# A change to a kernel

A Trainium2 kernel in raw Bass. Each change is traced through the code before it is run; then its result is given, and at the end why.

## The inputs

From the reference program:

~~~python
D_MODEL = 1024
BATCH = 1
SEQ = 256
DEPTH = 2
CTX_LEN = 256
GRID_W = 64
N_MOD = 9
D_FF = 2816
NORM_EPS = 1e-6
ATT_HEADS = 8
ATT_KV_HEADS = 2
ATT_GROUP = ATT_HEADS // ATT_KV_HEADS
ATT_HD = 128
WINDOW = 128
ATT_BLOCK = 128
ROPE_THETA = 10000.0
ML_HEADS = 4
ML_HD = 256
ML_CHUNK = 64
GDN_HEADS = 8
GDN_HD = 128
GDN_CHUNK = 64
CONV_K = 5
N_BRANCH = 3
ATT_Q_W = ATT_HEADS * ATT_HD
ATT_KV_W = ATT_KV_HEADS * ATT_HD
ML_W = ML_HEADS * ML_HD
GDN_W = GDN_HEADS * GDN_HD
IN_SPLITS = (ATT_Q_W, ATT_KV_W, ATT_KV_W, ML_W, ML_W, ML_W, ML_W, 2 * ML_HEADS, 2 * ML_HEADS,
             GDN_W, GDN_W, GDN_W, GDN_W, 2 * GDN_HEADS, 2 * GDN_HEADS, N_BRANCH * D_MODEL)
N_IN = ATT_Q_W + 2 * ATT_KV_W + 4 * ML_W + 4 * ML_HEADS + 4 * GDN_W + 4 * GDN_HEADS + N_BRANCH * D_MODEL
CTX_OUTPUT_ONLY_PARTS = (0, 3, 6, 9, 12, 15)
kernel_name = 'hybrid_gated_parallel_mixer_dit_trunk'
~~~

The reference program's inputs, by name, type and shape:

~~~text
x: float32 [1, 256, 1024]
c: float32 [1, 1024]
ctx: float32 [1, 256, 1024]
c_ctx: float32 [1024]
w_ada: float32 [2, 1024, 9216]
b_ada: float32 [2, 9216]
norm_w: float32 [2, 3, 1024]
ffn_w_gate: float32 [2, 2, 1024, 2816]
ffn_w_up: float32 [2, 2, 1024, 2816]
ffn_w_down: float32 [2, 2, 2816, 1024]
w_in: float32 [2, 1024, 12848]
attn_qk_norm: float32 [2, 2, 128]
attn_sink: float32 [2, 8]
ml_i_bias: float32 [2, 2, 4]
ml_f_bias: float32 [2, 2, 4]
ml_norm_w: float32 [2, 4, 256]
gdn_conv_w: float32 [2, 3, 5, 1024]
gdn_a_log: float32 [2, 2, 8]
gdn_dt_bias: float32 [2, 2, 8]
gdn_norm_w: float32 [2, 128]
w_branch: float32 [2, 3, 1024, 1024]
w_out: float32 [2, 1024, 1024]
~~~

## The kernel

This version passes the check below. Parts that the changes do not touch are left out, as marked.

~~~python
from contextlib import contextmanager
import numpy as np
import concourse.bass as bass
from concourse import mybir
F32 = mybir.dt.float32
F32R = mybir.dt.float32r
BF16 = mybir.dt.bfloat16
ALU = mybir.AluOpType
ACT = mybir.ActivationFunctionType
AX = mybir.AxisListType
P = 128
DEPTH, D, DFF, NMOD = 2, 1024, 2816, 9
KT = D // P
FT = DFF // P
CTX, SEQ = 256, 256
T = CTX + SEQ
NB = T // P
HALVES = ((0, CTX), (CTX, T))
EPS = 1e-6
FAR = 1e30
AH, AKV, AG = 8, 2, 4
MH, MT = 4, 2
GH = 8
# ... lines 24 to 31 left out
S_COND = DEPTH * S_LAYER
S_ALL = S_COND + 16
C_ID, C_ONE, C_ROT, C_COS, C_SIN, C_WIN, C_MIN, C_LEV = 0, 128, 256, 384, 640, 896, 1408, 1664
# ... lines 35 to 42 stand in the diff
        self.sem, self.per, self.times, self.credit = sem, per, times, credit
    def n(self, run, turn, j):
        return turn * self.per + (run * self.times * self.per + j + 1 + self.credit)
class Chain:
    def __init__(self, eng, sem):
        self.eng, self.sem, self.count, self.turn = eng, sem, 0, None
    def __call__(self, ins):
        ins.then_inc(self.sem, 1)
        self.count += 1
        self.eng.wait_ge(self.sem, self.count if self.turn is None else self.turn + self.count)
    @contextmanager
    def turns(self, start, end, per):
        base = self.count
        with self.eng.Fori(start, end) as i:
            self.turn = (i - start) * per
            yield i
        assert self.count == base + per, (self.count - base, per)
        self.turn = None
# ... lines 61 to 69 left out
def weight_jobs(w_gates, w_gate, w_up, w_down, w_in, w_branch, w_out):
    jobs = {}
    for step in STEPS:
# ... lines 73 to 79 left out
        elif kind == "gates":
            jobs[step] = [Job(1, [(w_gates[l], 0, KT, P * j, 0) for j in range(2)])]
        elif kind == "gdn":
            jobs[step] = [Job(GH, [(w_in[l], 0, KT, OFF[c], P) for c in (9, 10, 11, 12)])]
        elif kind == "mlstm":
            jobs[step] = [Job(MH, [(w_in[l], 0, KT, OFF[c] + P * t, MT * P) for c in (3, 4, 5, 6) for t in range(MT)])]
        elif kind == "attn":
            jobs[step] = [Job(1, [(w_in[l], 0, KT, OFF[1] + P * g, 0), (w_in[l], 0, KT, OFF[2] + P * g, 0)]
                              + [(w_in[l], 0, KT, OFF[0] + P * (AG * g + q), 0) for q in range(AG)])
                          for g in range(AKV)]
        elif kind == "merge":
            units = []
            for j in range(2):
                units += [(w_in[l], 0, KT, OFF[15] + p * D + P * j, 2 * P), (w_branch[l, p], 0, KT, P * j, 2 * P)]
            jobs[step] = [Job(KT // 2, units)]
        elif kind == "out":
# ... lines 96 to 99 left out
def trunk_kernel(nc, tokens, smalls, consts, levels, w_ada, w_gates, w_gate, w_up, w_down, w_in, w_branch,
# ... lines 101 to 104 left out
    def place(name, shape, dt, where=None):
        size = int(np.prod(shape[1:])) * (2 if dt == BF16 else 4)
        where = at if where is None else where
        where[0] = (where[0] + 31) // 32 * 32
        t = nc.alloc_sbuf_tensor_at(name, shape, dt, offset=where[0])
        where[0] += size
        assert where[0] <= top, (name, where[0], top)
        return t
# ... lines 113 to 118 left out
    con = place("con", [P, C_ALL], F32)
    lev = place("lev", [P, M_ALL], BF16)
    sml = place("sml", [P, S_ALL], F32)
# ... lines 122 to 127 stand in the diff
    a = [arena]
    wide = [place(f"wide{j}", [P, KT, 512], F32, a) for j in range(2)]
    lev_f = place("lev_f", [P, M_ALL], F32, a)
    a = [arena]
    sq = place("sq", [P, KT, T], F32, a)
    rms = place("rms", [P, T], F32, a)
# ... lines 134 to 159 left out
    padded = place("padded", [P, 3, 2, CTX + 2 * PAD], F32, a)
    conv = place("conv", [P, 3, T], F32, a)
# ... lines 162 to 183 left out
    m_qkv = place("m_qkv", [P, 3, MT, T], F32, a)
    m_gate = place("m_gate", [P, MT, T], F32, a)
    m_vtok = place("m_vtok", [P, NB, MT * P], F32, a)
    m_w = place("m_w", [P, NB, T], F32, a)
    m_den = place("m_den", [P, T], F32, a)
    m_floor = place("m_floor", [P, T], F32, a)
    m_h = place("m_h", [P, MT, T], F32, a)
    m_tmp = place("m_tmp", [P, MT, T], F32, a)
    m_pick = place("m_pick", [P, 2, P], F32, a)
    m_wn = place("m_wn", [P, MT], F32, a)
    m_col = place("m_col", [P, 2, NB], F32, a)
# ... lines 195 to 200 stand in the diff
    t_pt = place("t_pt", [P, 2, NB, AG * P], F32, a)
    t_o = place("t_o", [P, AG, P], F32, a)
    t_col = place("t_col", [P, 3, 6], F32, a)
# ... lines 204 to 207 left out
    bank = [nc.alloc_psum_tensor(f"bank{i}", [P, 512], F32) for i in range(8)]
# ... lines 209 to 215 left out
    unit_done = nc.alloc_semaphore("unit_done")
# ... lines 217 to 219 left out
    mod_done = event("mod_done", 1, 1)
    dve_step, pool_turn, sp_turn = (nc.alloc_semaphore(n) for n in ("dve_step", "pool_turn", "sp_turn"))
    sq_done = event("sq_done", KT, 1)
    ss_done = event("ss_done", 1, 1)
    rvar_done = event("rvar_done", 1, 1)
    rms_done = event("rms_done", 1, 1)
# ... lines 226 to 241 left out
    qk_ss = event("qk_ss", 2, GH)
    qk_var = event("qk_var", 2, GH)
    qk_rms = event("qk_rms", 2, GH)
# ... lines 245 to 276 left out
    o_ss = event("o_ss", 1, GH)
    o_var = event("o_var", 1, GH)
    o_rms = event("o_rms", 1, GH)
    head_done = event("head_done", 1, GH, credit=1)
    m_filled = event("m_filled", 8, MH, credit=8)
    m_vt = event("m_vt", MT, MH)
    m_vt_ready = event("m_vt_ready", MT, MH, credit=MT)
# ... lines 284 to 293 left out
    m_ss = event("m_ss", 1, MH)
    m_var = event("m_var", 1, MH)
    m_rms = event("m_rms", 1, MH)
    m_head = event("m_head", 1, MH, credit=1)
    NU = 2 + AG
    t_filled = event("t_filled", NU, AKV, credit=NU)
    t_sqd = event("t_sqd", NU - 1, AKV)
    t_ss = event("t_ss", NU - 1, AKV)
    t_var = event("t_var", NU - 1, AKV)
    t_rms = event("t_rms", NU - 1, AKV)
    t_normed = event("t_normed", NU - 1, AKV)
    t_turned = event("t_turned", NU - 1, AKV)
    t_roped = event("t_roped", NU - 1, AKV)
    t_vt = event("t_vt", 1, AKV)
    t_vt_ready = event("t_vt_ready", 1, AKV)
    NQ = NB * AG
# ... lines 310 to 325 left out
    def n_first(l):
        return AG * b_first(l)
# ... lines 328 to 338 left out
    def reach(d, sb):
# ... lines 340 to 343 left out
        else:
            lo = 0 if t0 < CTX else CTX
            spans += [(lo, t0, False)] if lo < t0 else []
            spans += [(CTX, T, False)] if t0 < CTX else []
# ... lines 348 to 370 left out
    def _(sp):
# ... lines 372 to 383 left out
        def load(u, turn_units, i, unit):
# ... lines 385 to 389 left out
            src = w[row:row + P * kn, bass.ds(i * step + col, P)] if not isinstance(i, int) else \
                w[row:row + P * kn, i * step + col:i * step + col + P]
            sp.dma_start(raw[:, u % 4, 0:kn * P].rearrange("p (k n) -> p k n", k=kn),
                         src.rearrange("(k p) n -> p k n", p=P)).then_inc(raw_landed[u % 4], 16)
# ... lines 394 to 405 left out
        sp.wait_ge(stream_ready.sem, stream_ready.n(len([s for s in STEPS if s[0] == "norm"]) - 1, 0, KT - 1))
        sp.dma_start(out.rearrange("(k p) t -> p k t", p=P),
                     H[:, :].rearrange("p (k t) -> p k t", k=KT)[:, :, CTX:T]).then_inc(out_done, 16)
# ... lines 409 to 460 left out
    def _(pe):
        mm = nc.tensor.matmul
        def unit(u, i, m, kn, dst, hi, lo, start=True, stop=True, ready=None):
# ... lines 464 to 489 left out
        def norm(l, j):
# ... lines 491 to 494 left out
            last.then_inc(ss_done.sem, 1)
# ... lines 496 to 515 left out
        def gates(step, l):
# ... lines 517 to 522 left out
            for b in range(NB):
                last = nc.tensor.transpose(bank[2][:, P * b:P * b + P], gate_a[:, P * b:P * b + P], ident)
            last.then_inc(gate_pe.sem, 1)
            for b in range(NB):
                last = nc.tensor.transpose(bank[3][:, P * b:P * b + P], rows_m[:, P * b:P * b + P], ident)
            last.then_inc(gate_pe.sem, 1)
        def gdn_head(l, h, u0):
# ... lines 530 to 532 left out
            for j in range(4):
                if j == 0:
                    pe.wait_ge(conv_filled.sem, conv_filled.n(l, h, -1))
                elif j == 1:
# ... lines 537 to 541 left out
            for j in range(2):
                pe.wait_ge(qk_sq.sem, qk_sq.n(l, h, j))
                mm(bank[2 + j][:, :], ones, conv[:, j, :], start=True, stop=True).then_inc(qk_ss.sem, 1)
            for d in range(2):
                pe.wait_ge(pick_ready.sem, pick_ready.n(l, h, d))
                mm(bank[4 + 2 * d][:, :], pick[:, d, :], rows_m[:, :], start=True,
                   stop=True).then_inc(gam_row.sem, 1)
            pe.wait_ge(qk_var.sem, qk_var.n(l, h, 1))
            pe.wait_ge(conv_silu.sem, conv_silu.n(l, h, 2))
            for b in range(NB):
                last = nc.tensor.transpose(bank[2][:, blocks(b)], v_t[:, blocks(b)], ident)
            last.then_inc(tok_t.sem, 1)
            pe.wait_ge(qk_ready.sem, qk_ready.n(l, h, 1))
            for b in range(NB):
                last = nc.tensor.transpose(bank[3][:, blocks(b)], k_t[:, blocks(b)], ident)
            last.then_inc(tok_t.sem, 1)
            for j, x in enumerate((k_t, q_t)):
                pe.wait_ge(tok_ready.sem, tok_ready.n(l, h, j))
                for b in range(NB):
                    last = mm(bank[2 + j][:, blocks(b)], k_t[:, blocks(b)], x[:, blocks(b)], start=True, stop=True)
                last.then_inc(kk_done.sem, 1)
            for d in range(2):
                pe.wait_ge(l_ready.sem, l_ready.n(l, h, d))
                for b in range(NB):
                    last = nc.tensor.transpose(bank[5 + 2 * d][:, blocks(b)], prod[:, d, b, :], ident)
                last.then_inc(l_turned.sem, 1)
            for d in range(2):
                pe.wait_ge(inv0_ready.sem, inv0_ready.n(l, h, d))
                for b in range(NB):
                    last = nc.tensor.transpose(bank[4 + 2 * d][:, blocks(b)], inv[:, d, b, :], ident)
                last.then_inc(inv0_turned.sem, 1)
            for v in range(NL):
                for d in range(2):
# ... lines 575 to 580 left out
                    for b in range(NB):
                        last = mm(bank[4 + 2 * d][:, blocks(b)], decay[:, d, b, :], inv_t[:, d, b, :],
                                  start=True, stop=True)
                    last.then_inc(prod_done.sem, 1)
                for d in range(2):
                    j = 2 * v + d
                    pe.wait_ge(prod_ready.sem, prod_ready.n(l, h, j))
                    for b in range(NB):
                        last = mm(bank[5 + 2 * d][:, blocks(b)], inv[:, d, b, :], prod[:, d, b, :],
                                  start=True, stop=True)
                    if v < NL - 1:
                        for b in range(NB):
                            last = mm(bank[4 + 2 * d][:, blocks(b)], prod[:, d, b, :], inv[:, d, b, :],
                                      start=True, stop=True)
                    last.then_inc(corr_done.sem, 1)
            for i in range(NB):
                for d in range(2):
# ... lines 598 to 601 left out
                    elif i > 0:
                        pe.wait_ge(state_ready.sem, state_ready.n(l, h, 2 * (i - 1) + d))
                        mm(bank[4 + 2 * d][:, 0:P], k_t[:, blocks(b)], state[:, d, :], start=True,
                           stop=True).then_inc(ks_done.sem, 1)
                for d in range(2):
                    b = scan_order(d)[i]
                    if i > 0:
                        mm(bank[5 + 2 * d][:, blocks(b)], state[:, d, :], q_dec[:, d, b, :], start=True, stop=False)
                    pe.wait_ge(resid_ready.sem, resid_ready.n(l, h, 2 * i + d))
                    mm(bank[4 + 2 * d][:, P:2 * P], inv_t[:, d, b, :], resid[:, d, :], start=True,
                       stop=True).then_inc(v_new_done.sem, 1)
                for d in range(2):
                    b = scan_order(d)[i]
                    pe.wait_ge(v_new_ready.sem, v_new_ready.n(l, h, 2 * i + d))
                    if i < NB - 1:
                        mm(bank[4 + 2 * d][:, 2 * P:3 * P], k_end[:, d, b, :], v_new[:, d, :], start=True,
                           stop=True).then_inc(ds_done.sem, 1)
                    last = mm(bank[5 + 2 * d][:, blocks(b)], v_new[:, d, :], p_t[:, d, b, :], start=i == 0,
# ... lines 620 to 623 left out
            mm(bank[2][:, :], ones, conv[:, 0, :], start=True, stop=True).then_inc(o_ss.sem, 1)
# ... lines 625 to 627 left out
        def mlstm_head(l, h, u0):
# ... lines 629 to 633 left out
            for v in range(MT):
# ... lines 635 to 637 left out
                for b in range(NB):
                    last = nc.tensor.transpose(bank[5 + v][:, P * b:P * b + P],
                                               m_qkv[:, 2, v, P * b:P * b + P], ident)
                last.then_inc(m_vt.sem, 1)
            for sb in range(NB):
                dst, c0, t0 = kq_view(sb)
                for v in range(MT):
                    last = mm(dst[:, c0:c0 + T - t0], m_qkv[:, 1, v, P * sb:P * sb + P], m_qkv[:, 0, v, t0:T],
                              start=v == 0, stop=v == MT - 1)
                if sb != 2:
                    last.then_inc(m_kq.sem, 1)
            for d in range(2):
                pe.wait_ge(m_picked.sem, m_picked.n(l, h, d))
                if d == 0:
                    pe.wait_ge(m_vt_ready.sem, m_vt_ready.n(l, h, MT - 1))
                else:
                    pe.wait_ge(m_added.sem, m_added.n(l, h, 0))
                mm(bank[5][:, :], m_pick[:, d, :], rows_m[:, :], start=True, stop=True)
                mm(bank[6][:, :], m_pick[0:64, d, :], rows_n[0:64, :], start=True, stop=True).then_inc(m_rows.sem, 1)
                pe.wait_ge(m_weighted.sem, m_weighted.n(l, h, d))
                pe.wait_ge(m_filled.sem, m_filled.n(l, h, 7))
                for n in range(1 + MT):
                    dst = bank[7] if n == 0 else bank[n - 1]
                    for i, sb in enumerate(by_reach(d)):
                        w = ones if n == 0 else m_vtok[:, sb, P * (n - 1):P * n]
                        for c0, c1 in joined(d, sb):
                            last = mm(dst[:, c0:c1], w, m_w[:, sb, c0:c1], start=i == 0, stop=i == NB - 1)
                last.then_inc(m_num.sem, 1)
            pe.wait_ge(m_sq.sem, m_sq.n(l, h, 0))
            for v in range(MT):
                last = mm(bank[5][:, :], ones, m_tmp[:, v, :], start=v == 0, stop=v == MT - 1)
            last.then_inc(m_ss.sem, 1)
        def mlstm(step, l):
# ... lines 671 to 691 stand in the diff
                b, q = divmod(n, AG)
                keys = CTX if b < 2 else T
                if n >= n_first(l) + 2:
                    pe.wait_ge(t_exp.sem, t_exp.n(l, g, n - 2))
                mm(bank[5 + n % 2][:, 0:keys], t_raw[:, 2 + q, P * b:P * b + P], t_raw[:, 0, 0:keys],
                   start=True, stop=True).then_inc(t_scored.sem, 1)
            def blend(b):
                kb = 2 if b < 2 else NB
                pe.wait_ge(t_pcopied.sem, t_pcopied.n(l, g, AG * b + AG - 1))
                if b > b_first(l):
                    pe.wait_ge(t_ocopy.sem, t_ocopy.n(l, g, b - 1))
                for k in range(kb):
                    last = mm(bank[7][:, :], t_vtok[:, k, :], t_pt[:, b % 2, k, :], start=k == 0, stop=k == kb - 1)
# ... lines 705 to 707 left out
            for n in range(n_first(l), NQ):
                b, q = divmod(n, AG)
# ... lines 710 to 715 left out
                for k in range(kb):
                    last = nc.tensor.transpose(bank[2 + n % 2][:, P * k:P * k + P],
                                               t_s[:, n % 3, P * k:P * k + P], ident)
# ... lines 719 to 746 left out
        for step in STEPS:
# ... lines 748 to 750 left out
            elif kind == "ffn":
                ffn(step, l, p)
            elif kind == "gates":
                gates(step, l)
            elif kind == "gdn":
                gdn(step, l)
            elif kind == "mlstm":
                mlstm(step, l)
            elif kind == "attn":
                attn(step, l)
            elif kind == "merge":
                merge(step, l, p)
            elif kind == "out":
                project_out(step, l)
    @blk.scalar
# ... lines 766 to 779 stand in the diff
                    last = nc.scalar.activation(sq[:, k, a0:a1], sq[:, k, a0:a1], ACT.Identity,
                                                scale=nscale[:, l, j, k, c:c + 1],
                                                bias=mod[:, l, 3 * j * KT + k, c:c + 1])
# ... lines 783 to 790 left out
        def gates(step, l):
# ... lines 792 to 794 left out
            A(gate_a[0:64, :], bank[0][0:64, :], ACT.Identity, bias=sml[0:64, s0 + S_BA:s0 + S_BA + 1])
            A(gate_a[64:P, :], bank[0][64:P, :], ACT.Sigmoid).then_inc(gate_act.sem, 1)
            A(coef[:, :], sml[:, s0 + S_ALOG:s0 + S_ALOG + 1], ACT.Exp).then_inc(gate_act.sem, 1)
# ... lines 798 to 800 left out
            A(sofp[:, :], sofp[:, :], ACT.Exp, scale=-1.0).then_inc(gate_act.sem, 1)
            act.wait_ge(gate_act.sem, gate_act.n(l, 0, 3))
            A(sofp[:, :], sofp[:, :], ACT.Ln, bias=1.0).then_inc(gate_act.sem, 1)
            act.wait_ge(gate_dve.sem, gate_dve.n(l, 0, 2))
            A(col_b[:, :, :], col_g[:, :, 64:P], ACT.Exp).then_inc(gate_act.sem, 1)
        def gdn_head(l, h, u0):
            A = nc.scalar.activation
            for j in range(3):
                act.wait_ge(unit_done, h * 4 + (u0 + j + 1))
                act.wait_ge(conv_done.sem, conv_done.n(l, h, j - 3))
                A(padded[:, j, :, PAD:PAD + CTX], bank[j % 2][:, :].rearrange("p (s t) -> p s t", s=2),
                  ACT.Copy).then_inc(conv_filled.sem, 1)
# ... lines 813 to 815 left out
            for j in range(3):
                act.wait_ge(conv_done.sem, conv_done.n(l, h, j))
                A(qkv[:, j, :], conv[:, j, :], ACT.Silu).then_inc(conv_silu.sem, 1)
# ... lines 819 to 827 stand in the diff
                  ACT.Exp).then_inc(exp_gam.sem, 1)
                act.wait_ge(arg_ready.sem, arg_ready.n(l, h, d))
                A(decay[:, d, :, :], decay[:, d, :, :], ACT.Exp).then_inc(decay_done.sem, 1)
            for j, dst in enumerate((v_tok, k_tok)):
                act.wait_ge(tok_t.sem, tok_t.n(l, h, j))
                A(dst[:, :, :], bank[2 + j][:, :].rearrange("p (b t) -> p b t", b=NB),
                  ACT.Copy).then_inc(tok_ready.sem, 1)
            for d in range(2):
                act.wait_ge(inv0_turned.sem, inv0_turned.n(l, h, d))
                A(inv_t[:, d, :, :], bank[4 + 2 * d][:, :].rearrange("p (b t) -> p b t", b=NB),
                  ACT.Copy).then_inc(inv0_copied.sem, 1)
            for j in range(2 * NL):
                d = j % 2
                act.wait_ge(prod_done.sem, prod_done.n(l, h, j))
                A(prod[:, d, :, :], bank[4 + 2 * d][:, :].rearrange("p (b t) -> p b t", b=NB),
                  ACT.Copy).then_inc(prod_ready.sem, 1)
            for j in range(2 * NB):
                d = j % 2
                act.wait_ge(v_new_done.sem, v_new_done.n(l, h, j))
                A(v_new[:, d, :], bank[4 + 2 * d][:, P:2 * P], ACT.Copy).then_inc(v_new_ready.sem, 1)
            act.wait_ge(o_done.sem, o_done.n(l, h, 0))
# ... lines 849 to 856 stand in the diff
                gdn_head(l, h, first_unit[step, 0])
        def mlstm_head(l, h, u0):
            A = nc.scalar.activation
            for j in range(8):
# ... lines 861 to 863 left out
                if j < 6:
                    A(m_qkv[:, j // 2, j % 2, :], bank[j % 2][:, :], ACT.Copy,
                      scale=(MT * P) ** -0.5 if j < 2 else 1.0).then_inc(m_filled.sem, 1)
                else:
                    A(m_gate[:, j % 2, :], bank[j % 2][:, :], ACT.Sigmoid).then_inc(m_filled.sem, 1)
            for v in range(MT):
# ... lines 870 to 875 stand in the diff
                for sb in range(NB):
                    for t0, t1, diagonal in reach(d, sb):
                        w = m_w[:, sb, t0:t1]
                        if diagonal:
                            last = A(w, w, ACT.Exp)
                        else:
                            last = A(w, bank[5][:, t0:t1], ACT.Exp, bias=m_col[:, d, sb:sb + 1])
                last.then_inc(m_exp.sem, 1)
                act.wait_ge(m_num.sem, m_num.n(l, h, d))
                A(m_den[:, :], bank[7][:, :], ACT.Abs).then_inc(m_abs.sem, 1)
            act.wait_ge(m_added.sem, m_added.n(l, h, 1))
# ... lines 887 to 913 stand in the diff
                k = l * S_LAYER + S_SINK + AG * g + q
                act.wait_ge(t_masked.sem, t_masked.n(l, g, n))
                A(c[:, 2:3], sml[:, k:k + 1], ACT.Exp, bias=c[:, 1:2])
                src = bank[5 + n % 2][:, 0:keys] if b < 2 else t_s[:, n % 3, :]
                A(t_s[:, n % 3, 0:keys], src, ACT.Exp, bias=c[:, 1:2], accum_out=c[:, 3:4]).then_inc(t_exp.sem, 1)
            exps(n_first(l))
            for n in range(n_first(l), NQ):
                b, q = divmod(n, AG)
# ... lines 922 to 927 left out
                A(t_pt[:, b % 2, 0:kb, P * q:P * q + P], bank[2 + n % 2][:, 0:P * kb].rearrange(
                    "p (k t) -> p k t", k=kb), ACT.Copy).then_inc(t_pcopied.sem, 1)
                if q == 2 and b > b_first(l) or n == NQ - 1:
                    for c in ([b - 1] if n < NQ - 1 else [b]):
# ... lines 932 to 935 left out
                        A(t_o[:, :, :], bank[7][:, :].rearrange("p (q t) -> p q t", q=AG),
                          ACT.Copy).then_inc(t_ocopy.sem, 1)
# ... lines 938 to 947 left out
        for e in (m_filled, m_vt_ready, t_filled, conv_filled):
# ... lines 949 to 952 left out
        act.wait_ge(mod_done.sem, 1)
        for step in STEPS:
# ... lines 955 to 957 left out
            elif kind == "ffn":
                ffn(step, l, p)
            elif kind == "gates":
                gates(step, l)
            elif kind == "gdn":
                gdn(step, l)
            elif kind == "mlstm":
                mlstm(step, l)
            elif kind == "attn":
                attn(step, l)
            elif kind == "merge":
                merge(step, l, p)
    @blk.vector
    def _(dve):
        step_of = Chain(dve, dve_step)
        V = nc.vector
        def modulation():
            dve.wait_ge(dma_small, 64)
            step_of(V.tensor_copy(lev[:, :], lev_f[:, :]))
            for l in range(DEPTH):
                dve.wait_ge(ada_done.sem, ada_done.n(0, 0, (l + 1) * NMOD * 2 - 1))
                b = sml[:, l * S_LAYER + S_BADA:l * S_LAYER + S_BADA + NMOD * KT].unsqueeze(2)
                step_of(V.tensor_tensor(mod[:, l, :, :], bank[l][:, 0:2 * NMOD * KT].rearrange(
                    "p (n c) -> p n c", c=2), b.to_broadcast([P, NMOD * KT, 2]), ALU.add))
                for j in range(3):
                    w = sml[:, l * S_LAYER + S_NORM + KT * j:l * S_LAYER + S_NORM + KT * (j + 1)].unsqueeze(2)
                    step_of(V.scalar_tensor_tensor(
                        out=nscale[:, l, j, :, :], in0=mod[:, l, (3 * j + 1) * KT:(3 * j + 2) * KT, :], scalar=1.0,
# ... lines 986 to 998 stand in the diff
            for k in range(KT):
                dve.wait_ge(nmod_done.sem, nmod_done.n(r, 0, k))
# ... lines 1001 to 1003 left out
        def residual(n, i, l, j, src):
            at_n = (i * 4 + n) * T
            for c, (a0, a1) in enumerate(HALVES):
                h = H[:, bass.ds(at_n + a0, a1 - a0)] if not isinstance(i, int) else H[:, at_n + a0:at_n + a1]
                last = V.scalar_tensor_tensor(out=h, in0=src[:, a0:a1], scalar=rgate[:, l, j, i * 4 + n, c:c + 1],
                                              in1=h, op0=ALU.mult, op1=ALU.add)
# ... lines 1010 to 1032 left out
        def gates(step, l):
# ... lines 1034 to 1036 left out
            def scan(dst, src, rows, reverse, length, reset, op0, op1, data0):
                prev = None
                for n, t0 in enumerate(range(0, T, length)):
# ... lines 1040 to 1042 left out
                    views = [x[rows, cut][:, ::-1] if reverse else x[rows, cut] for x in (dst, data0, src)]
                    step_of(V.tensor_tensor_scan(views[0], views[1], views[2], prev, op0, op1))
                    e = t0 if reverse else t0 + length - 1
                    prev = dst[rows, e:e + 1]
            step_of(V.memset(unit_row[:, :], 1.0))
            dve.wait_ge(unit_done, u0 + 2)
            V.tensor_scalar(zed[:, :], bank[1][:, :], col(S_BB), col(S_SGN), ALU.add,
                            ALU.mult).then_inc(gate_dve.sem, 1)
            dve.wait_ge(gate_act.sem, gate_act.n(l, 0, 4))
            step_of(V.scalar_tensor_tensor(out=zed[:, :], in0=zed[:, :], scalar=0.0, in1=sofp[:, :],
                                           op0=ALU.max, op1=ALU.add))
            step_of(V.tensor_scalar(zed[:, :], zed[:, :], coef[:, 0:1], -1.0, ALU.mult, ALU.mult))
            for d in range(2):
                scan(cum, zed, slice(32 * d, 32 * d + 32), d == 1, CTX, T, ALU.mult, ALU.add, unit_row)
                scan(cum, zed, slice(64 + 32 * d, 96 + 32 * d), d == 1, P, P, ALU.mult, ALU.add, unit_row)
            step_of(V.tensor_tensor(gate_a[0:64, :], gate_a[0:64, :], cum[0:64, :], ALU.subtract))
            for d in range(2):
                scan(run_max, gate_a, slice(32 * d, 32 * d + 32), d == 1, CTX, T, ALU.max, ALU.max, gate_a)
# ... lines 1061 to 1064 left out
            for j, dst in enumerate((col_a, col_g)):
                dve.wait_ge(gate_pe.sem, gate_pe.n(l, 0, j))
                c = V.tensor_copy(dst[:, :, :], bank[2 + j][:, :].rearrange("p (b t) -> p b t", b=NB))
# ... lines 1068 to 1073 left out
        def gdn_head(l, h, u0):
# ... lines 1075 to 1080 left out
            for d in range(2):
                row = h + GD_ROW[d]
                for j, src in enumerate((col_g[:, :, bass.ds(row, 1)], col_a[:, :, bass.ds(row, 1)],
                                         col_b[:, :, bass.ds(row - 64, 1)])):
                    step_of(V.tensor_copy(lane_col[:, d, j, :].unsqueeze(2), src))
                V.tensor_copy(pick[:, d, :], con[:, bass.ds(row + C_ID, 1)].to_broadcast([P, P])).then_inc(
                    pick_ready.sem, 1)
            for j in range(3):
                dve.wait_ge(conv_filled.sem, conv_filled.n(l, h, j))
                acc = conv[:, j, :].rearrange("p (s t) -> p s t", s=2)
                for k in range(CONV_K):
                    tap = conv_w[:, j * CONV_K + k:j * CONV_K + k + 1]
                    src = padded[:, j, :, k:k + CTX]
                    if k == 0:
                        ins = V.tensor_scalar(acc, src, tap, None, ALU.mult)
                    else:
                        ins = V.scalar_tensor_tensor(out=acc, in0=src, scalar=tap, in1=acc, op0=ALU.mult,
                                                     op1=ALU.add)
                    if k < CONV_K - 1:
# ... lines 1100 to 1109 stand in the diff
            for d in range(2):
                dve.wait_ge(exp_gam.sem, exp_gam.n(l, h, d))
                for b in range(NB):
# ... lines 1113 to 1129 left out
            for d in range(2):
# ... lines 1131 to 1136 left out
                V.tensor_tensor(inv[:, d, :, :], ident.unsqueeze(1).to_broadcast([P, NB, P]), inv[:, d, :, :],
# ... lines 1138 to 1152 left out
            for i in range(NB):
                for d in range(2):
# ... lines 1155 to 1158 left out
                    else:
                        dve.wait_ge(ks_done.sem, ks_done.n(l, h, 2 * (i - 1) + d))
                        V.scalar_tensor_tensor(
                            out=resid[:, d, :], in0=bank[4 + 2 * d][:, 0:P], scalar=lane_col[:, d, 2, b:b + 1],
                            in1=v_beta[:, d, b, :], op0=ALU.mult, op1=ALU.add).then_inc(resid_ready.sem, 1)
                if i < NB - 1:
                    for d in range(2):
# ... lines 1166 to 1170 left out
                        else:
                            V.scalar_tensor_tensor(
                                out=state[:, d, :], in0=state[:, d, :], scalar=end_col[:, d, 1, b:b + 1],
                                in1=bank[4 + 2 * d][:, 2 * P:3 * P], op0=ALU.mult,
                                op1=ALU.add).then_inc(state_ready.sem, 1)
# ... lines 1176 to 1184 stand in the diff
                                           scalar=sml[:, s0 + S_GDN:s0 + S_GDN + 1], in1=g_gate[:, :],
                                           op0=ALU.mult, op1=ALU.mult))
            hi, lo = y_hi[:, bass.ds(h * T, T)], y_lo[:, bass.ds(h * T, T)]
            step_of(V.tensor_copy(hi, o_sum[:, :]))
            V.tensor_tensor(lo, o_sum[:, :], hi.bitcast(F32), ALU.subtract).then_inc(head_done.sem, 1)
        def gdn(step, l):
            V.memset(padded[:, :, :, :].rearrange("p a b c -> p (a b c)"), 0.0).then_inc(pad_zeroed.sem, 1)
            dve.wait_ge(pad_zeroed.sem, pad_zeroed.n(l, 0, 0))
            with step_of.turns(0, GH, GDN_STEPS) as h:
# ... lines 1194 to 1196 left out
        def mlstm_head(l, h, u0):
# ... lines 1198 to 1202 left out
            for d in range(2):
                dve.wait_ge(m_rows.sem, m_rows.n(l, h, d))
                for sb in range(NB):
                    cut = slice(P * sb, P * sb + P)
                    last = V.scalar_tensor_tensor(
                        out=m_w[:, sb, cut], in0=bank[5][:, cut], scalar=m_col[:, d, sb:sb + 1],
                        in1=con[:, C_MIN + P * d:C_MIN + P * d + P], op0=ALU.add, op1=ALU.min)
# ... lines 1210 to 1212 left out
                for sb in range(NB):
                    src, c0, f = kq_view(sb)
                    for t0, t1 in joined(d, sb):
                        w = m_w[:, sb, t0:t1]
                        last = V.tensor_tensor(w, src[:, c0 + t0 - f:c0 + t1 - f], w, ALU.mult)
                last.then_inc(m_weighted.sem, 1)
                dve.wait_ge(m_abs.sem, m_abs.n(l, h, d))
                step_of(V.tensor_tensor(m_den[:, :], m_den[:, :], m_floor[:, :], ALU.max))
                step_of(V.reciprocal(m_den[:, :], m_den[:, :]))
                if d == 0:
                    for v in range(MT):
                        last = V.tensor_tensor(m_h[:, v, :], bank[v][:, :], m_den[:, :], ALU.mult)
                else:
                    for v in range(MT):
# ... lines 1227 to 1235 stand in the diff
                step_of(V.tensor_tensor(m_h[:, v, :], m_h[:, v, :], m_den[:, :], ALU.mult))
                step_of(V.scalar_tensor_tensor(out=m_h[:, v, :], in0=m_h[:, v, :], scalar=m_wn[:, v:v + 1],
                                               in1=m_gate[:, v, :], op0=ALU.mult, op1=ALU.mult))
                hi, lo = (y[:, bass.ds((h * MT + v) * T, T)] for y in (y_hi, y_lo))
# ... lines 1240 to 1242 left out
        def mlstm(step, l):
            with step_of.turns(0, MH, MLSTM_STEPS) as h:
                mlstm_head(l, h, first_unit[step, 0])
        def attn_group(l, g, u0):
            s0 = l * S_LAYER
            step_of(V.tensor_scalar(t_w[:, 0:1], sml[:, s0 + S_QKN:s0 + S_QKN + 1], P ** -0.5, None, ALU.mult))
            step_of(V.tensor_copy(t_w[:, 1:2], sml[:, s0 + S_QKN + 1:s0 + S_QKN + 2]))
# ... lines 1250 to 1261 stand in the diff
                V.tensor_tensor(lat, lat, t_rot[:, :], ALU.add).then_inc(t_roped.sem, 1)
            def split_o(b):
                dve.wait_ge(t_ocopy.sem, t_ocopy.n(l, g, b))
                hi, lo = (y[:, :].rearrange("p (h t) -> p h t", h=KT)[:, AG * g:AG * g + AG, P * b:P * b + P]
# ... lines 1266 to 1268 left out
            def row_max(n):
                b, q = divmod(n, AG)
                keys, c = (CTX if b < 2 else T), t_col[:, n % 3, :]
# ... lines 1272 to 1277 left out
                else:
                    step_of(V.tensor_copy(x[:, 0:CTX], scores[:, 0:CTX]))
                    step_of(V.tensor_tensor(x[:, CTX:T], scores[:, CTX:T],
                                            con[:, C_WIN + (b - 2) * SEQ:C_WIN + (b - 1) * SEQ], ALU.add))
                    step_of(V.tensor_reduce(c[:, 0:1], x, AX.X, ALU.max))
                k = s0 + S_SINK + AG * g + q
# ... lines 1284 to 1286 left out
            for n in range(n_first(l), NQ):
                b, q = divmod(n, AG)
                keys, c = (CTX if b < 2 else T), t_col[:, n % 3, :]
# ... lines 1290 to 1293 left out
                step_of(V.tensor_tensor(c[:, 4:5], c[:, 2:3], c[:, 3:4], ALU.add))
                step_of(V.reciprocal(c[:, 5:6], c[:, 4:5]))
# ... lines 1296 to 1302 left out
        def merge(step, l, p):
            u0, r = first_unit[step, 0], merge_run[step]
            opens = not any(s[0] == "merge" for s in STEPS[STEPS.index(step) - 2:STEPS.index(step)]) and                 ("gates", l, 0) in STEPS[STEPS.index(step) - 3:STEPS.index(step)]
            with step_of.turns(0, KT // 2, 0 if opens else 2) as i:
                for j in range(2):
# ... lines 1308 to 1313 left out
                    else:
                        step_of(V.tensor_tensor(b_tmp[:, j, :], b_gate[:, j, :], bank[2 * j + 1][:, :], ALU.mult))
                        V.tensor_tensor(y, y, b_tmp[:, j, :], ALU.add).then_inc(b_done.sem, 1)
# ... lines 1317 to 1332 left out
        for step in STEPS:
# ... lines 1334 to 1336 left out
            elif kind == "ffn":
                ffn(step, l, p)
            elif kind == "gates":
                gates(step, l)
            elif kind == "gdn":
                gdn(step, l)
            elif kind == "mlstm":
                mlstm(step, l)
            elif kind == "attn":
                attn(step, l)
            elif kind == "merge":
                merge(step, l, p)
            elif kind == "out":
                project_out(step, l)
    block.__exit__(None, None, None)
def _layout(**inputs):
# ... lines 1353 to 1358 left out
    for l in range(DEPTH):
# ... lines 1360 to 1366 left out
        s[:, S_MLN:S_MLN + MH * MT] = tiles(a["ml_norm_w"][l].reshape(-1), MH * MT)
# ... lines 1368 to 1378 left out
    wg = np.zeros((DEPTH, D, 2 * P), f)
# ... lines 1380 to 1401 left out
    tok = np.arange(SEQ)
    for i in range(P):
        pos = (tok // 64 if i < half else tok % 64).astype(f)
        ang = pos * inv[i % quarter]
        con[i, C_COS:C_COS + SEQ] = np.cos(ang)
        con[i, C_SIN:C_SIN + SEQ] = np.sin(ang)
    for b in range(2):
        q = b * P + np.arange(P)[:, None]
        con[:, C_WIN + b * SEQ:C_WIN + (b + 1) * SEQ] = np.where(np.abs(np.arange(SEQ)[None] - q) <= 128, 0.0, -FAR)
# ... lines 1411 to 1433 left out
~~~

## The check

Each version is built for the chip and then run in the instruction-level simulator with its race detector on. The run must end, and the outputs must be finite and agree with the reference within bounds. A version can fail by a data race, a semaphore race, a deadlock, NaN or inf, wrong values, a read of memory that it has not written, or a refusal by the build. The simulator fills memory that was never written with NaN and refuses most reads of bytes that still belong to an earlier tile.

## Change 1, to the kernel above

~~~diff
--- before.py
+++ after.py
@@ -35,8 +35,8 @@
 DOWN_CUTS = ((0, 8), (8, 7), (15, 7))
 LEVELS = (1, 2, 4, 8, 16, 32, 64)
 C_ALL = C_LEV
-GDN_STEPS = 37
-MLSTM_STEPS = 16
+GDN_STEPS = 34
+MLSTM_STEPS = 15
 M_ALL = 2 * len(LEVELS) * P
 class Event:
     def __init__(self, sem, per, times, credit=0):
@@ -122,6 +122,7 @@
     cond = place("cond", [P, KT, 2], F32)
     mod = place("mod", [P, DEPTH, NMOD * KT, 2], F32)
     nscale = place("nscale", [P, DEPTH, 3, KT, 2], F32)
+    eps_col = place("eps_col", [P, 1], F32)
     rgate = place("rgate", [P, DEPTH, 3, KT, 2], F32)
     arena = at[0]
     ident, ones, rot = con[:, C_ID:C_ID + P], con[:, C_ONE:C_ONE + P], con[:, C_ROT:C_ROT + P]
@@ -195,6 +196,7 @@
     a = [branch]
     t_raw = place("t_raw", [P, 6, T], F32, a)
     t_sq = place("t_sq", [P, 2, T], F32, a)
+    t_root = place("t_root", [P, 2, T], F32, a)
     t_rot = place("t_rot", [P, SEQ], F32, a)
     t_vtok = place("t_vtok", [P, NB, P], F32, a)
     t_s = place("t_s", [P, 3, T], F32, a)
@@ -671,21 +673,32 @@
             with pe.Fori(0, MH) as h:
                 mlstm_head(l, h, first_unit[step, 0])
         def attn_group(l, g, u0):
+            def mean_square(j):
+                pe.wait_ge(t_sqd.sem, t_sqd.n(l, g, j))
+                mm(bank[3][:, :], ones, t_sq[:, j % 2, :], start=True, stop=True).then_inc(t_ss.sem, 1)
+            def rotary_partner(j):
+                pe.wait_ge(t_normed.sem, t_normed.n(l, g, j))
+                if j > 0:
+                    pe.wait_ge(t_roped.sem, t_roped.n(l, g, j - 1))
+                mm(bank[4][:, 0:SEQ], rot, t_raw[:, 0 if j == 0 else j + 1, CTX:T], start=True,
+                   stop=True).then_inc(t_turned.sem, 1)
             for j in range(NU):
                 pe.wait_ge(t_filled.sem, t_filled.n(l, g, j - 2))
                 unit(u0 + j, 0, 0, KT, bank[j % 2][:, :], xh, xl)
-            pe.wait_ge(t_filled.sem, t_filled.n(l, g, 1))
-            for b in range(NB):
-                last = nc.tensor.transpose(bank[2][:, P * b:P * b + P], t_raw[:, 1, P * b:P * b + P], ident)
-            last.then_inc(t_vt.sem, 1)
-            for j in range(NU - 1):
-                pe.wait_ge(t_sqd.sem, t_sqd.n(l, g, j))
-                if j > 0:
-                    pe.wait_ge(t_roped.sem, t_roped.n(l, g, j - 1))
-                mm(bank[3][:, :], ones, t_sq[:, 0, :], start=True, stop=True).then_inc(t_ss.sem, 1)
-                pe.wait_ge(t_normed.sem, t_normed.n(l, g, j))
-                n = 0 if j == 0 else j + 1
-                mm(bank[4][:, 0:SEQ], rot, t_raw[:, n, CTX:T], start=True, stop=True).then_inc(t_turned.sem, 1)
+                if j == 1:
+                    mean_square(0)
+                elif j == 2:
+                    for b in range(NB):
+                        last = nc.tensor.transpose(bank[2][:, P * b:P * b + P], t_raw[:, 1, P * b:P * b + P], ident)
+                    last.then_inc(t_vt.sem, 1)
+                    rotary_partner(0)
+                elif j > 2:
+                    mean_square(j - 2)
+                if j > 3:
+                    rotary_partner(j - 3)
+            mean_square(AG)
+            rotary_partner(AG - 1)
+            rotary_partner(AG)
             pe.wait_ge(t_vt_ready.sem, t_vt_ready.n(l, g, 0))
             pe.wait_ge(t_roped.sem, t_roped.n(l, g, NU - 2))
             def score(n):
@@ -766,14 +779,21 @@
     def _(act):
         def silu(dst, src):
             return nc.scalar.activation(dst, src, ACT.Silu)
+        def inv_root(dst, src, scale, turn, logged, done):
+            nc.scalar.activation(dst, src, ACT.Ln, scale=scale, bias=eps_col[:, 0:1]).then_inc(logged[0].sem, 1)
+            act.wait_ge(logged[0].sem, logged[0].n(*turn, logged[1]))
+            nc.scalar.activation(dst, dst, ACT.Exp, scale=-0.5).then_inc(done.sem, 1)
+        def log_exp_tables():
+            act.preload_act_table_set("natural_log_exp_and_others")
         def norm(l, j):
             r = norm_run(l, j)
             for k in range(KT):
                 if r > 0:
                     act.wait_ge(stream_ready.sem, stream_ready.n(r - 1, 0, k))
                 nc.scalar.activation(sq[:, k, :], H[:, T * k:T * k + T], ACT.Square).then_inc(sq_done.sem, 1)
-            act.wait_ge(rvar_done.sem, rvar_done.n(r, 0, 0))
-            nc.scalar.activation(rms[:, :], rms[:, :], ACT.Sqrt).then_inc(rms_done.sem, 1)
+            log_exp_tables()
+            act.wait_ge(ss_done.sem, ss_done.n(r, 0, 0))
+            inv_root(rms[:, :], bank[7][:, :], 1.0 / D, (r, 0), (rvar_done, 0), rms_done)
             for k in range(KT):
                 act.wait_ge(nmul_done.sem, nmul_done.n(r, 0, k))
                 for c, (a0, a1) in enumerate(HALVES):
@@ -819,9 +839,10 @@
                 if j < 2:
                     act.wait_ge(conv_silu.sem, conv_silu.n(l, h, j))
                     A(conv[:, j, :], qkv[:, j, :], ACT.Square).then_inc(qk_sq.sem, 1)
+            log_exp_tables()
             for j in range(2):
-                act.wait_ge(qk_var.sem, qk_var.n(l, h, j))
-                A(conv[:, j, :], conv[:, j, :], ACT.Sqrt).then_inc(qk_rms.sem, 1)
+                act.wait_ge(qk_ss.sem, qk_ss.n(l, h, j))
+                inv_root(conv[:, j, :], bank[2 + j][:, :], 1.0, (l, h), (qk_var, j), qk_rms)
             for d in range(2):
                 act.wait_ge(gam_row.sem, gam_row.n(l, h, d))
                 A(inv_t[:, d, :, :], bank[4 + 2 * d][:, :].rearrange("p (b t) -> p b t", b=NB),
@@ -849,8 +870,8 @@
             A(o_sum[:, :], bank[5][:, :], ACT.Copy).then_inc(o_first.sem, 1)
             act.wait_ge(o_both.sem, o_both.n(l, h, 0))
             A(conv[:, 0, :], o_sum[:, :], ACT.Square).then_inc(o_sq.sem, 1)
-            act.wait_ge(o_var.sem, o_var.n(l, h, 0))
-            A(conv[:, 1, :], conv[:, 1, :], ACT.Sqrt).then_inc(o_rms.sem, 1)
+            act.wait_ge(o_ss.sem, o_ss.n(l, h, 0))
+            inv_root(conv[:, 1, :], bank[2][:, :], 1.0 / P, (l, h), (o_var, 0), o_rms)
         def gdn(step, l):
             act.wait_ge(pad_zeroed.sem, pad_zeroed.n(l, 0, 0))
             with act.Fori(0, GH) as h:
@@ -870,6 +891,7 @@
                 act.wait_ge(m_vt.sem, m_vt.n(l, h, v))
                 A(m_vtok[:, :, P * v:P * v + P], bank[5 + v][:, :].rearrange("p (b t) -> p b t", b=NB),
                   ACT.Copy).then_inc(m_vt_ready.sem, 1)
+            log_exp_tables()
             for d in range(2):
                 act.wait_ge(m_arg.sem, m_arg.n(l, h, d))
                 A(m_floor[:, :], bank[6][:, :], ACT.Exp)
@@ -887,27 +909,35 @@
             for v in range(MT):
                 last = A(m_tmp[:, v, :], m_h[:, v, :], ACT.Square)
             last.then_inc(m_sq.sem, 1)
-            act.wait_ge(m_var.sem, m_var.n(l, h, 0))
-            A(m_den[:, :], m_den[:, :], ACT.Sqrt).then_inc(m_rms.sem, 1)
+            act.wait_ge(m_ss.sem, m_ss.n(l, h, 0))
+            inv_root(m_den[:, :], bank[5][:, :], 1.0 / (MT * P), (l, h), (m_var, 0), m_rms)
         def mlstm(step, l):
             with act.Fori(0, MH) as h:
                 mlstm_head(l, h, first_unit[step, 0])
         def attn_group(l, g, u0):
             A = nc.scalar.activation
+            log_exp_tables()
+            def root(j):
+                act.wait_ge(t_ss.sem, t_ss.n(l, g, j))
+                inv_root(t_root[:, j % 2, :], bank[3][:, :], 1.0 / P, (l, g), (t_var, j), t_rms)
             for j in range(NU):
                 act.wait_ge(unit_done, u0 + j + 1)
                 A(t_raw[:, j, :], bank[j % 2][:, :], ACT.Copy).then_inc(t_filled.sem, 1)
-            act.wait_ge(t_vt.sem, t_vt.n(l, g, 0))
-            A(t_vtok[:, :, :], bank[2][:, :].rearrange("p (b t) -> p b t", b=NB),
-              ACT.Copy).then_inc(t_vt_ready.sem, 1)
-            for j in range(NU - 1):
-                n = 0 if j == 0 else j + 1
-                act.wait_ge(t_filled.sem, t_filled.n(l, g, n))
-                if j > 0:
-                    act.wait_ge(t_roped.sem, t_roped.n(l, g, j - 1))
-                A(t_sq[:, 0, :], t_raw[:, n, :], ACT.Square).then_inc(t_sqd.sem, 1)
-                act.wait_ge(t_var.sem, t_var.n(l, g, j))
-                A(t_sq[:, 1, :], t_sq[:, 1, :], ACT.Sqrt).then_inc(t_rms.sem, 1)
+                if j != 1:
+                    n = 0 if j == 0 else j - 1
+                    act.wait_ge(t_filled.sem, t_filled.n(l, g, j))
+                    if n >= 2:
+                        act.wait_ge(t_ss.sem, t_ss.n(l, g, n - 2))
+                    A(t_sq[:, n % 2, :], t_raw[:, j, :], ACT.Square).then_inc(t_sqd.sem, 1)
+                if j == 1:
+                    root(0)
+                elif j == 2:
+                    act.wait_ge(t_vt.sem, t_vt.n(l, g, 0))
+                    A(t_vtok[:, :, :], bank[2][:, :].rearrange("p (b t) -> p b t", b=NB),
+                      ACT.Copy).then_inc(t_vt_ready.sem, 1)
+                elif j > 2:
+                    root(j - 2)
+            root(AG)
             def exps(n):
                 b, q = divmod(n, AG)
                 keys, c = (CTX if b < 2 else T), t_col[:, n % 3, :]
@@ -986,13 +1016,10 @@
                         in1=w.to_broadcast([P, KT, 2]), op0=ALU.add, op1=ALU.mult))
                     step_of(V.tensor_scalar(rgate[:, l, j, :, :], mod[:, l, (3 * j + 2) * KT:(3 * j + 3) * KT, :],
                                             1.0 if j == 1 else 0.5, None, ALU.mult))
-            V.memset(rms[:, :], 0.0).then_inc(mod_done.sem, 1)
+            V.memset(eps_col[:, :], EPS).then_inc(mod_done.sem, 1)
             dve.wait_ge(mod_done.sem, 1)
         def norm(l, j):
             r = norm_run(l, j)
-            dve.wait_ge(ss_done.sem, ss_done.n(r, 0, 0))
-            step_of(V.tensor_scalar(rms[:, :], bank[7][:, :], 1.0 / D, EPS, ALU.mult, ALU.add))
-            V.reciprocal(rms[:, :], rms[:, :]).then_inc(rvar_done.sem, 1)
             dve.wait_ge(rms_done.sem, rms_done.n(r, 0, 0))
             for k in range(KT):
                 V.tensor_tensor(sq[:, k, :], H[:, T * k:T * k + T], rms[:, :], ALU.mult).then_inc(nmul_done.sem, 1)
@@ -1100,10 +1127,6 @@
                         step_of(ins)
                 ins.then_inc(conv_done.sem, 1)
             for j in range(2):
-                dve.wait_ge(qk_ss.sem, qk_ss.n(l, h, j))
-                step_of(V.tensor_scalar(conv[:, j, :], bank[2 + j][:, :], EPS, None, ALU.add))
-                V.reciprocal(conv[:, j, :], conv[:, j, :]).then_inc(qk_var.sem, 1)
-            for j in range(2):
                 dve.wait_ge(qk_rms.sem, qk_rms.n(l, h, j))
                 V.scalar_tensor_tensor(out=qkv[:, j, :], in0=qkv[:, j, :], scalar=P ** -0.5 if j == 0 else 1.0,
                                        in1=conv[:, j, :], op0=ALU.mult, op1=ALU.mult).then_inc(qk_ready.sem, 1)
@@ -1176,9 +1199,6 @@
             dve.wait_ge(o_done.sem, o_done.n(l, h, 1))
             dve.wait_ge(o_first.sem, o_first.n(l, h, 0))
             V.tensor_tensor(o_sum[:, :], o_sum[:, :], bank[7][:, :], ALU.add).then_inc(o_both.sem, 1)
-            dve.wait_ge(o_ss.sem, o_ss.n(l, h, 0))
-            step_of(V.tensor_scalar(conv[:, 1, :], bank[2][:, :], 1.0 / P, EPS, ALU.mult, ALU.add))
-            V.reciprocal(conv[:, 1, :], conv[:, 1, :]).then_inc(o_var.sem, 1)
             dve.wait_ge(o_rms.sem, o_rms.n(l, h, 0))
             step_of(V.tensor_tensor(o_sum[:, :], o_sum[:, :], conv[:, 1, :], ALU.mult))
             step_of(V.scalar_tensor_tensor(out=o_sum[:, :], in0=o_sum[:, :],
@@ -1227,9 +1247,6 @@
                         step_of(V.tensor_tensor(m_tmp[:, v, :], bank[v][:, :], m_den[:, :], ALU.mult))
                         last = V.tensor_tensor(m_h[:, v, :], m_h[:, v, :], m_tmp[:, v, :], ALU.add)
                 last.then_inc(m_added.sem, 1)
-            dve.wait_ge(m_ss.sem, m_ss.n(l, h, 0))
-            step_of(V.tensor_scalar(m_den[:, :], bank[5][:, :], 1.0 / (MT * P), EPS, ALU.mult, ALU.add))
-            V.reciprocal(m_den[:, :], m_den[:, :]).then_inc(m_var.sem, 1)
             dve.wait_ge(m_rms.sem, m_rms.n(l, h, 0))
             step_of(V.tensor_copy(m_wn[:, :], sml[:, bass.ds(h * MT + l * S_LAYER + S_MLN, MT)]))
             for v in range(MT):
@@ -1250,12 +1267,9 @@
             for j in range(NU - 1):
                 n = 0 if j == 0 else j + 1
                 x, lat = t_raw[:, n, :], t_raw[:, n, CTX:T]
-                dve.wait_ge(t_ss.sem, t_ss.n(l, g, j))
-                step_of(V.tensor_scalar(t_sq[:, 1, :], bank[3][:, :], 1.0 / P, EPS, ALU.mult, ALU.add))
-                V.reciprocal(t_sq[:, 1, :], t_sq[:, 1, :]).then_inc(t_var.sem, 1)
                 dve.wait_ge(t_rms.sem, t_rms.n(l, g, j))
                 V.scalar_tensor_tensor(out=x, in0=x, scalar=t_w[:, 1:2] if j == 0 else t_w[:, 0:1],
-                                       in1=t_sq[:, 1, :], op0=ALU.mult, op1=ALU.mult).then_inc(t_normed.sem, 1)
+                                       in1=t_root[:, j % 2, :], op0=ALU.mult, op1=ALU.mult).then_inc(t_normed.sem, 1)
                 dve.wait_ge(t_turned.sem, t_turned.n(l, g, j))
                 step_of(V.tensor_tensor(t_rot[:, :], bank[4][:, 0:SEQ], con[:, C_SIN:C_SIN + SEQ], ALU.mult))
                 step_of(V.tensor_tensor(lat, lat, con[:, C_COS:C_COS + SEQ], ALU.mult))
~~~

### Trace

1. The hunks in order:
- Constants: GDN_STEPS 37 to 34, MLSTM_STEPS 16 to 15.
- New `eps_col` [P,1], before the arena.
- New `t_root` [P,2,T], 4096 bytes per partition, in the attention area.
- PE `attn_group`: unit projection, v transposes (bank 2), mean squares (bank 3) and rotary products (bank 4) become interleaved. The waits on `t_filled(1)` and, before the mean square, on `t_roped(j-1)` go.
- ScalarE: `inv_root` (Ln, self wait, Exp) and `log_exp_tables`; `norm` reads bank 7 into `rms`.
- gdn: banks 2 and 3 into `conv`; output norm from bank 2 into `conv[:,1]`.
- mlstm: bank 5 into `m_den`, plus a preload.
- ScalarE `attn_group`: copies, squares and roots interleaved.
- VectorE: `memset` of `eps_col`; the add-eps and reciprocal blocks removed in norm, gdn (two), mlstm and attention; `t_root` replaces `t_sq[:,1]`.

2. Step counts. The gdn removals take out one `step_of` in a loop of two trips and one in the output norm: 37 - 3 = 34. mlstm loses one: 16 - 1 = 15. Norm and attention sit outside the gdn and mlstm `turns`, so those assertions agree. Closed.

3. `eps_col`: who writes it before the first Ln? `V.memset(eps_col[:, :], EPS).then_inc(mod_done.sem, 1)`, and ScalarE does `act.wait_ge(mod_done.sem, 1)` before the step loop. It is below the arena, so no arena tile overlaps it. The dropped `rms` memset leaves no unwritten read, because Ln writes all of `rms` before Exp reads it. Closed by `mod_done`.

4. Formula and legality. Exp(-0.5 * Ln(scale*x + EPS)) is the inverse root that the reciprocal and Sqrt gave. The Trainium skill's ScalarE page states func(scale * in + bias), with a per-partition bias pointer and PSUM operands allowed, and puts exp and ln together in `natural_log_exp_and_others`. Whether the builder accepts `preload_act_table_set` is not settled by a printed line. The self wait on `logged` orders Exp after Ln.

5. Norm: `rms` is overwritten in run r+1 while VectorE may still read it? ScalarE waited for each `nmul_done` of run r before going on. Bank 7 is filled before `ss_done`, and the later norm's squares follow on ScalarE. Closed.

6. gdn. Does bank 2 get transposes while Ln reads it? PE waits `qk_var.n(l, h, 1)`, now the increment of the second Ln, which follows the first. Bank 3 transposes wait `qk_ready`, after `qk_rms`. Ln overwrites `conv[:,j]` only after `qk_ss`, when the matmul has read it. The output Ln into `conv[:,1]` comes after `o_both`, by which time VectorE has passed its `qk_ready` operations. Closed.

7. mlstm. Ln writes `m_den` after ScalarE waited `m_added(1)`, past VectorE's last read of it in the loop. Bank 5 is complete at `m_ss`. VectorE's final use waits `m_rms`. Closed.

8. Attention v transposes. PE trips: j=0 unit into bank 0; j=1 unit into bank 1, then `mean_square(0)`, waiting `t_sqd(0)`; j=2 waits `t_filled.n(l, g, 0)`, runs the unit into bank 0, then reads `t_raw[:, 1, ...]` in four transposes. Who writes `t_raw[:,1]`? ScalarE trip 1: `A(t_raw[:, j, :], bank[j % 2][:, :], ACT.Copy).then_inc(t_filled.sem, 1)`.
Is PE past that increment? With the credit of 6 removed, the trip 2 wait asks for one copy of this group, index 0. `t_sqd(0)` comes from ScalarE trip 0, before copy 1. The old `pe.wait_ge(t_filled.sem, t_filled.n(l, g, 1))` is deleted. The first wait that would imply copy 1 is `t_normed(0)` in `rotary_partner(0)`, which follows the transposes. So nothing printed orders the copy's SBUF write before the transposes' read. The body of `unit` (lines 464 to 489) is left out, but no `ready` argument is passed here. The unit's matmuls may give the copy time to finish, yet elapsed time is not an order. This is a data race on `t_raw[:,1]`.

9. Bank 3. From trip 3 on, ScalarE trip j issues the Square of index j-1 and then `root(j-2)`. Index 1: Square 1 is in trip 2, after `root(0)` in trip 1, so `mean_square(1)` is safe. Index 2: Square 2 is in trip 3 and increments `t_sqd`; only then comes `root(1)`, whose Ln reads bank 3.
PE trip 4 does `unit` (waiting `t_filled(2)`, from ScalarE trip 2) and then `mean_square(2)`, whose only wait is `t_sqd(2)`. Is there an earlier PE wait that implies Ln 1? Up to there the latest is `t_normed(0)`, which implies `root(0)` only. `t_var(1)` is waited on by ScalarE alone. So the matmul into bank 3 and the Ln reading bank 3 are unordered.
The same at index 3: PE has passed `rotary_partner(1)`, hence root 1, but Ln 2 follows Square 3. Last, `mean_square(AG)`, index 4: PE has passed `t_normed(2)`, while Ln 3 follows Square 4. Three unordered pairs per group. The PSUM page warns that TensorE writing and ScalarE reading one bank and quadrant at once is a collision with wrong data.

10. `t_root[:, j % 2]` reuse. `root(2)` overwrites slot 0, read by VectorE for index 0. `root(2)` waits `t_ss(2)`, and PE reached `mean_square(2)` only after `t_normed(0)`. `root(3)` follows `t_normed(1)` likewise, and `root(4)` follows `t_normed(2)`. Closed. `t_sq` reuse: Square n waits `t_ss(n-2)`. Closed.

11. Bank 4: `rotary_partner(j)` waits `t_roped(j-1)`, so VectorE's read of it is over. Deadlock: trip 2 on PE waits `t_normed(0)`, needing `root(0)` in ScalarE trip 1, which needs `t_ss(0)` and unit 1, both issued earlier on PE. Trip 4 needs `t_normed(1)`, from ScalarE trip 3, which needs unit 3 and `mean_square(1)`, both in PE trip 3. No cycle appears. VectorE's operations proceed in index order.

12. Space: the added 4 KiB cannot be totalled, since the base offset is omitted.

13. Weighing. Two faults remain, both unordered accesses: the v transposes of `t_raw[:,1]` without copy 1's increment, met first, in the first attention group; and bank 3 rewritten by `mean_square(2)` onward against Ln of the preceding index. Neither depends on the schedule for being unordered, so a race detector should flag one. The residual doubt lies in the omitted `unit` body and the preload call. Forecast: a data race.

Verdict before the run: it fails with a data race (chance of passing: 4 in 100).

### Result

The version failed with a data race.

~~~text
RaceCondition: Single-core race (core 0)
READ(t_raw_121) without proper synchronization with prior op WRITE(t_raw_121) which is Activation instruction #593, but this READ is only synchronized with Activation instructions through #592.
Prior Instruction I-10722 : ACT Activation wait:S[unit_done]>=168 out=[dt.float32@t_raw_121_set+512:[[3072, 128], [1, 512]]] in=[dt.float32@bank1_set:[[512, 128], [1, 512]], 0, 1, 0] func=ActivationFunctionType.Copy  update:S[t_filled]++1
Current Instruction I-6026 :  PE Matmult out=[dt.float32@bank2_set:[[512, 128], [1, 128]]] in=[dt.float32@con_55_set:[[1664, 128], [1, 128]], dt.float32@t_raw_121_set+512:[[3072, 128], [1, 128]]] start_tensor_calc=True stop_tensor_calc=True is_transpose=True tile_size=(128, 128) tile_position=(0, 0) 
~~~

## Trying a fix

Step 8 found this fault: PE's I-6026 reads `t_raw_121` at +512, slot 1, synchronized only through Activation #592, while ScalarE copy #593 writes it. The transposes need `t_filled` index 1. Step 9's bank 3 pairs need `t_var` index j-1 before `mean_square(j)`.

~~~diff
--- before.py
+++ after.py
@@ -676,4 +676,6 @@
             def mean_square(j):
                 pe.wait_ge(t_sqd.sem, t_sqd.n(l, g, j))
+                if j > 0:
+                    pe.wait_ge(t_var.sem, t_var.n(l, g, j - 1))
                 mm(bank[3][:, :], ones, t_sq[:, j % 2, :], start=True, stop=True).then_inc(t_ss.sem, 1)
             def rotary_partner(j):
@@ -689,4 +691,5 @@
                     mean_square(0)
                 elif j == 2:
+                    pe.wait_ge(t_filled.sem, t_filled.n(l, g, 1))
                     for b in range(NB):
                         last = nc.tensor.transpose(bank[2][:, P * b:P * b + P], t_raw[:, 1, P * b:P * b + P], ident)
~~~

Copy 1 now precedes the transposes, and each Ln's read of bank 3 precedes its rewrite. No cycle appears: `mean_square(4)` needs `root(3)` in ScalarE trip 5, which needs unit 5 and `t_ss(3)`, both issued earlier on PE. Both semaphores rise only from ScalarE, in order. No count or space changes. The remaining risk is a later bank or arena reuse resting on left-out lines, or numerical bounds. Chance of passing: 84 in 100.

The patched version passed the check.

The run confirms that the patched version passes the simulator's check; it was not run on a chip. The patch cures the named race, since copy 1's own increment now precedes the transposes. It gives up any overlap of those transposes with copy 1, and of `mean_square(j)` with Ln j-1. At j = 1 the added `t_var` wait repeats an order that `t_sqd` already gave. Neither hunk was tested alone, so the bank 3 hunk is not proven by a run.

## Why change 1 failed

The deciding rule comes from the code and the message: where one engine reads what another wrote, a semaphore wait must cover the producing instruction. Before the change the transposes stood behind the whole unit loop, whose own waits on `t_filled` reached copy 3 and so covered copy 1 (the separate wait on copy 1 repeated that order), and the wait on `t_roped` for the preceding index kept each mean square behind the read of its bank. For bank 3, a matmul must wait until the last reader of its output bank is done, here an Ln on ScalarE.

The Trainium skill's architecture page says engines synchronize only through semaphores and that unsynced access is a real hazard. Yet the matmuls of unit 2 stand between, so whether a chip would read stale bytes is unclear (not run).

The trace in hindsight. The forecast was right, and step 8 decided it: same slice, same missing wait, same engine pair as the message. Step 9's pairs hold by the code: `mean_square(2)`, `(3)` and `(4)` against Ln 1, 2 and 3 on bank 3, while index 1 is ordered through Square 1, issued after `root(0)`. The patched version closes them; the message does not report that second fault, and no run shows it alone. Step 4's open doubt about `preload_act_table_set` and step 12's about space are settled for this check by the patched version. Step 8 left the omitted `unit` body open; the message confirms that nothing there ordered the read.

To carry over. When a phase is interleaved into a producer loop and an up-front wait is deleted, list for each moved read the highest index that the remaining waits imply, and compare it with the index the read needs; do the same for each PSUM bank or buffer whose writer or last reader was moved, to another place in the order or to another engine.
